# A change to a kernel

A Trainium2 kernel in Tile. Each change is traced through the code before it is run; then its result is given, and at the end why.

## The inputs

From the reference program:

~~~python
D_MODEL = 1024
BATCH = 1
SEQ = 512
DEPTH = 2
N_MIXERS = 2
N_A = (DEPTH + N_MIXERS - 1) // N_MIXERS
N_B = DEPTH // N_MIXERS
RWKV_HEAD = 64
RWKV_HEADS = D_MODEL // RWKV_HEAD
D_DECAY_LORA = max(32, int(round(1.8 * D_MODEL ** 0.5 / 32)) * 32)
D_AAA_LORA = max(32, int(round(1.8 * D_MODEL ** 0.5 / 32)) * 32)
D_MV_LORA = max(32, int(round(1.3 * D_MODEL ** 0.5 / 32)) * 32)
D_GATE_LORA = max(32, int(round(0.6 * D_MODEL ** 0.8 / 32)) * 32)
GN_EPS = RWKV_HEAD * 1e-5
ATT_HEADS = 16
ATT_HEAD_DIM = D_MODEL // ATT_HEADS
KV_LATENT = 128
IDX_HEADS = 8
IDX_DIM = 64
TOPK_MAX = 256
TOPK_DIV = 4
Q_BLOCK = 128
DSA_PROJ = ATT_HEADS * ATT_HEAD_DIM + KV_LATENT + IDX_HEADS * IDX_DIM + IDX_DIM + IDX_HEADS
REL_BUCKETS = 32
REL_MAX_DIST = 128
FFN_HIDDEN = -(-8 * D_MODEL // (3 * 256)) * 256
DEEPNORM_ALPHA = (2 * DEPTH) ** 0.25
DEEPNORM_BETA = (8 * DEPTH) ** -0.25
LN_EPS = 1e-5
DEPTH_2 = 1
D_CONV = D_MODEL // 2
CONV_WIDTH = 31
M_INNER = D_MODEL // 2
def setup_inputs(seed=0):
    out = dict(first_inputs(seed))
    for name, value in second_inputs(seed + 1).items():
        if name != "x":
            out[name + "_2"] = value
    return out
def setup_inputs(seed=0):
    import zlib
    import numpy as np
    out = dict(_drawn_inputs(seed))
    spreads = {}
    factors = {'rwkv_w1': 8.0,
     'rwkv_w2': 8.0,
     'rwkv_a1': 4.34,
     'rwkv_a2': 4.394,
     'rwkv_k_k': 8.0,
     'rwkv_k_a': 5.073,
     'rwkv_lnx_g': 8.0,
     'rwkv_lnx_b': 7.549,
     'dsa_kv_norm': 8.0,
     'b_ada_2': 3.035,
     'g_norm1_2': 8.0,
     'conv_dw_b_2': 8.0,
     'conv_ln_g_2': 8.0,
     'conv_ln_b_2': 8.0,
     'qk_conv_b_2': 8.0,
     'm_norm_g_2': 8.0,
     'g_norm2_2': 4.995,
     'b_rg_2': 8.0,
     'b_re_2': 7.502,
     'g_final_2': 2.756}
    for name, (base, spread) in spreads.items():
        noise = np.random.default_rng([zlib.crc32(name.encode()), seed]).standard_normal(out[name].shape)
        drawn = base * np.exp(spread * noise) if base else spread * noise
        out[name] = __import__('jax').numpy.asarray(drawn.astype(out[name].dtype))
    for name, factor in factors.items():
        out[name] = (out[name] * factor).astype(out[name].dtype)
    return out
~~~

## The kernel

This version passes the check below. Parts that the changes do not touch are left out, as marked.

~~~python
import math
import numpy as np
import concourse.bass as bass
import concourse.tile as tile
from contextlib import ExitStack
from concourse import mybir
F32 = mybir.dt.float32
F32R = mybir.dt.float32r
BF16 = mybir.dt.bfloat16
I32 = mybir.dt.int32
AF = mybir.ActivationFunctionType
OP = mybir.AluOpType
AX = mybir.AxisListType
PSUM = bass.MemoryType.PSUM
DRAM = bass.MemoryType.DRAM
T, D = 512, 1024
KT = D // 128
TT = T // 128
# ... lines 19 to 32 left out
def pack(inp):
    A = {k: np.asarray(v) for k, v in inp.items()}
    P = {}
# ... lines 36 to 95 left out
        P[n] = _stat(A[n + "_2"][0]).reshape(4, 2, 128, 512).transpose(0, 2, 1, 3).reshape(4, 128, 1024)
# ... lines 97 to 113 left out
    P["up"] = np.tile(np.where(le > 0, 0, 1e30).astype(np.float32), (1, 4))
# ... lines 115 to 119 left out
def build(tc, I, O, stop=None):
    nc = tc.nc
    V, S, G, PE, SP = nc.vector, nc.scalar, nc.gpsimd, nc.tensor, nc.sync
# ... lines 123 to 129 left out
    psA = st.enter_context(tc.tile_pool(name="psA", bufs=1, space=PSUM))
    dram = st.enter_context(tc.tile_pool(name="dr", bufs=1, space=DRAM))
    def ps(tag="B", bufs=4):
        return psA.tile([128, 512], F32, tag=tag, bufs=bufs, name="ps" + tag)
# ... lines 134 to 146 left out
    def ada(i, blks):
        steps = [(b, k) for b in blks for k in range(KT)]
        with tc.tile_pool(name="ada", bufs=1, side="right") as P:
            ws = []
            adar = P.tile([128, 256], F32, name="adar2")
            V.memset(adar, 0.0)
            def load():
                ws.append(P.tile([128, D], F32, tag="adaw", bufs=16, name="adaw"))
# ... lines 155 to 176 left out
    def ada_steps(todo):
        steps = [(i, b, h, k) for i, b in todo for h in range(2) for k in range(KT)]
        ws = []
        def load():
            i, b, h, k = steps[len(ws)]
            ws.append((E.xp or adap).tile([128, 512], F32, tag="adaw", bufs=3, name="adaw"))
# ... lines 183 to 200 left out
        last = None
        for n, (i, b, h, k) in enumerate(steps):
# ... lines 203 to 206 left out
                acc = (E.xp or adap).tile([128, 512], F32, tag="adac", bufs=2, name="adac")
# ... lines 208 to 215 left out
            if k == KT - 1:
                last = i, b, h, acc
            yield 1
        finish(*last)
    E = Ctx()
    E.xp = E.wx = None
    E.pool, E.raws = {}, []
    E.modd = modd
# ... lines 224 to 229 left out
    late = []
    def moe_in(run):
        run(moe_prepare(E))
        E.M.late = late
# ... lines 234 to 243 left out
        t = wp.tile([128, 1024], F32, tag="raw", bufs=raw, name="raw")
# ... lines 245 to 247 left out
            h, l = (wp.tile([128, 1024], F32R, tag=x, bufs=hl, name=x) for x in ("whi", "wlo"))
# ... lines 249 to 255 left out
        P = tc.tile_pool(name="wx", bufs=1)
# ... lines 257 to 261 left out
                return [E.xp.tile([128, 1024], F32R, tag=x, bufs=3, name=x) for x in ("whi", "wlo")]
            return [p.tile([128, 1024], F32R, tag=x, bufs=n, name=x) for x in ("xhi", "xlo")]
        E.wx = parts
# ... lines 265 to 268 left out
    def stream(srcs, depth=2):
        srcs, ready = list(srcs), []
        def get():
            while srcs and len(ready) <= depth:
                ready.append(wchunk(srcs.pop(0), E.xp))
            return ready.pop(0)
# ... lines 275 to 281 left out
    def first_products(srcs, le=V):
        ws = [wchunk(x, E.xp, le=le) for x in srcs]
# ... lines 284 to 297 left out
        E.pool[0] = G.tensor_tensor(mv[:, 2:3], mv[:, 1:2], mhalf, OP.pow)
# ... lines 299 to 302 left out
    def open_main():
# ... lines 304 to 306 left out
        E.xp = st.enter_context(tc.tile_pool(name="main", bufs=1, side="right"))
        E.hp = st.enter_context(tc.tile_pool(name="resid", bufs=1, side="right"))
        E.res = new_res()
        E.hh_close = st.enter_context(ExitStack())
        hp = E.hh_close.enter_context(tc.tile_pool(name="feat", bufs=1, side="right"))
        E.hh = hp.tile([128, KT, T], F32R, name="hh")
        E.hl = hp.tile([128, KT, T], F32R, name="hl")
    def new_res():
        return [E.hp.tile([128, 1032], F32, tag=f"res{i}", bufs=1, name=f"res{i}")[:, 0:D] for i in range(TT)]
    def rows(idx, scale, q=S):
        E.arow = E.xp.tile([128, D], F32, tag="arow", bufs=1, name="arow")
        E.brow = E.xp.tile([128, D], F32, tag="brow", bufs=1, name="brow")
# ... lines 319 to 322 left out
    def out_proj(lhs, nk, wname, gt, finish, last=3, stats=True, begun=None, parts=None):
# ... lines 324 to 326 left out
        after = []
# ... lines 328 to 367 left out
    def to_feat(i, xn, Ac, Bc, parts=True):
        ts = slice(128 * i, 128 * i + 128)
        hs = []
        for q in range(2):
            h = E.xp.tile([128, 4, 128], F32, tag="adac", bufs=2, name="hf")
            ks = slice(4 * q, 4 * q + 4)
            o = ps("B")
# ... lines 375 to 390 left out
        return [E.xp.tile([128, 512], F32, tag="adaw", bufs=3, name="xn") for _ in range(2)]
# ... lines 392 to 435 left out
    def ffn(i, idx, ab, early):
        with tc.tile_pool(name="ffn", bufs=1) as P:
            ah = P.tile([128, 22, T], F32R, name="ah")
            al = P.tile([128, 22, T], F32R, name="al")
            hs = [(E.hh[:, k], E.hl[:, k]) for k in range(KT)]
# ... lines 441 to 445 left out
                    p = ps("B")
# ... lines 447 to 455 left out
            gt = gt_row(i, 5, E.xp)
# ... lines 457 to 481 left out
def dsa(E):
    tc, nc, I, cst = E.tc, E.nc, E.I, E.cst
    V, S, G, PE, SP, ps, col, tap = E.V, E.S, E.G, E.PE, E.SP, E.ps, E.col, E.tap
    mm3, split, wchunk, ident, xp = E.mm3, E.split, E.wchunk, E.ident, E.xp
    MK = -3.0e38
    WIDE = 2
    hs = [(E.hh[:, k], E.hl[:, k]) for k in range(KT)]
    with tc.tile_pool(name="dsa", bufs=1) as P:
# ... lines 490 to 492 left out
            o = ps("B")
            mm3(o[:m], [((wh[:, 128 * k:128 * k + m], wl[:, 128 * k:128 * k + m]), hs[k]) for k in range(KT)])
            return o
        def tmp():
# ... lines 497 to 506 left out
        o = ps("B")
# ... lines 508 to 511 left out
        SP.dma_start(rbd, bass.AP(tensor=rb.tensor, offset=rb.offset + 127, ap=[rb.ap[0], [-1, 128], [1, 256]]))
# ... lines 513 to 519 left out
        o = ps("B")
# ... lines 521 to 560 left out
                o = ps("B")
# ... lines 562 to 625 left out
                o = ps("B")
# ... lines 627 to 645 left out
        def gathered(n):
# ... lines 647 to 653 left out
                oT = ps("B")
# ... lines 655 to 699 left out
    gt = E.gt_row(1, 2, xp)
# ... lines 701 to 707 left out
def mixer(E):
    tc, nc, I, cst = E.tc, E.nc, E.I, E.cst
    V, S, G, PE, SP, ps, col, tap = E.V, E.S, E.G, E.PE, E.SP, E.ps, E.col, E.tap
    mm3, split, wchunk, ident, xp = E.mm3, E.split, E.wchunk, E.ident, E.xp
    hs = [(E.hh[:, k], E.hl[:, k]) for k in range(KT)]
# ... lines 713 to 715 left out
    with ExitStack() as s0:
        P = s0.enter_context(tc.tile_pool(name="mx", bufs=1))
# ... lines 718 to 721 left out
        def proj(m=128):
            wh, wl = weights()
            o = ps("B")
            mm3(o[:m], [((wh[:, 128 * k:128 * k + m], wl[:, 128 * k:128 * k + m]), hs[k]) for k in range(KT)])
            return o
        def tmp():
# ... lines 728 to 731 left out
        r4 = [E.hp.tile([128, 1032], F32, tag=f"res{i}", bufs=1, name=f"vo{i}") for i in range(TT)]
# ... lines 733 to 754 left out
        def glu(j):
            oa = early[0] if j == 0 else early[2] if j == 1 else proj()
            ob = early[1] if j == 0 else proj()
            sb = tmp()
            S.activation(sb, ob, AF.Tanh, scale=0.5)
            up = P.tile([128, T + 30], F32, tag="up", bufs=4, name="up")
            G.memset(up[:, 0:30], 0.0)
            V.scalar_tensor_tensor(up[:, 30:], sb, 1.0, oa, OP.add, OP.mult)
            S.activation(yc[j], up[:, 0:T], AF.Identity, scale=cw[:, j, 0:1], bias=col("conv_dw_b", j))
            ups.append(up)
# ... lines 765 to 770 left out
        def taps(n):
            with tc.issue_after(E.lo.ins):
                for _ in range(n):
                    next(conv, 0)
        def values():
            for n in range(2):
                acc = [ps("A") for _ in range(TT)]
                for ch in range(4):
                    wh, wl = weights()
                    for u in range(2):
                        k = 2 * ch + u
                        us = slice(512 * u, 512 * u + 512)
                        for i in range(TT):
                            ts = slice(128 * i, 128 * i + 128)
                            PE.matmul(acc[i], hs[k][0][:, ts], wh[:, us], start=k == 0, stop=False)
                            PE.matmul(acc[i], hs[k][0][:, ts], wl[:, us], start=False, stop=False)
                            PE.matmul(acc[i], hs[k][1][:, ts], wh[:, us], start=False, stop=k == KT - 1)
# ... lines 788 to 796 left out
            mg = tmp()
# ... lines 798 to 801 left out
        def short(j):
            o = proj()
            up = P.tile([128, T + 3], F32, tag="qup", bufs=2, name="qup")
            G.memset(up[:, 0:3], 0.0)
            S.copy(up[:, 3:T + 3], o)
            a = tmp()
            S.activation(a, up[:, 0:T], AF.Copy, scale=qw[:, j, 0:1])
            for t in range(1, 4):
                V.scalar_tensor_tensor(a, up[:, t:t + T], qw[:, j, t:t + 1], a, OP.mult, OP.add)
            S.activation(qk[:, j], a, AF.Silu, bias=col("qk_conv_b", j))
            if j < 4:
                S.activation(qk[:, j], qk[:, j], AF.Copy, scale=128 ** -0.5)
        def gates(P):
# ... lines 815 to 829 left out
            V.tensor_tensor(f4, f4, lf, OP.subtract)
# ... lines 831 to 837 left out
            V.tensor_tensor(ga[0:4], li, bc, OP.subtract)
            mp = P.tile([4, 5], F32, name="mp")
            V.memset(mp, 0.0)
            for c in range(TT):
                ts = slice(128 * c, 128 * c + 128)
# ... lines 843 to 847 left out
            V.tensor_tensor(xv, Gv, mp[:, 0:4, None].to_broadcast([4, 4, 128]), OP.subtract)
# ... lines 849 to 853 left out
            V.tensor_tensor(z4.rearrange("p (c t) -> p c t", t=128), ga[0:4].rearrange("p (c t) -> p c t", t=128),
                            Gv[:, :, 127:128].to_broadcast([4, 4, 128]), OP.subtract)
            S.activation(ga[96:100], z4, AF.Exp)
            sc4 = P.tile([4, 4], F32, name="sc4")
            V.tensor_tensor(sc4, mp[:, 0:4], Gv[:, :, 127], OP.subtract)
# ... lines 859 to 863 left out
            o = ps("B")
            PE.matmul(o[:, 0:16], ones[0:4], scd.rearrange("p c h -> p (c h)"), start=True, stop=True)
            S.copy(scb, o[:, 0:16])
            o = ps("B")
# ... lines 868 to 874 left out
        with tc.tile_pool(name="mx1", bufs=1) as P1:
            gt = gates(P1)
            next(gt)
            for _ in values():
                taps(6)
            for j in short_order:
                short(j)
                taps(2)
                if j == 2:
                    for _ in gt:
                        pass
        P2 = s0.enter_context(tc.tile_pool(name="mx2", bufs=1))
# ... lines 887 to 889 left out
        SP.dma_start(upm, I["up"])
        C = P2.tile([128, 4, 129], F32, name="C")
        exs, hxs = [None] * TT, [None] * TT
        def tok(c):
            return slice(128 * c, 128 * c + 128)
        def scores(c):
            ts = tok(c)
            o = ps("B")
# ... lines 898 to 901 left out
            for h in range(4):
                V.tensor_scalar(ex[:, h], o[:, 128 * h:128 * h + 128], gc[:, c, h:h + 1], 0.0, OP.subtract, OP.max)
            S.activation(ex, ex, AF.Exp, scale=-1.0)
            o = ps("B")
# ... lines 906 to 908 left out
        def state(c):
# ... lines 910 to 912 left out
            for p in range(2):
# ... lines 914 to 923 left out
                for e in range(2):
                    h = 2 * p + e
                    S.activation(hx[:, h], on[:, 129 * e:129 * e + 129], AF.Copy, scale=gc[:, c, 32 + h:33 + h])
                V.tensor_tensor(hx[:, 2 * p:2 * p + 2], iv, hx[:, 2 * p:2 * p + 2], OP.add)
            if c < TT - 1:
                o = ps("B")
# ... lines 930 to 961 left out
            for h in range(4):
                V.tensor_scalar(hm[:, h], hx[:, h, 0:128], mv[:, h, 0:1], rsd[:, h:h + 1], OP.subtract, OP.mult)
            V.tensor_tensor(hm, hm, v4(og[c]), OP.mult)
        def turned(c):
            ts = tok(c)
            o = ps("B")
            for h in range(4):
                PE.transpose(o[:, 128 * h:128 * h + 128], exs[c][:, h], ident)
            S.copy(mh[:, :, ts], v4(o))
            V.tensor_tensor(ml[:, :, ts], v4(o), mh[:, :, ts].bitcast(F32), OP.subtract)
# ... lines 972 to 977 left out
        for c in range(1, TT):
            scores(c)
            gate_a(2 * c - 1)
            turned(c - 1)
# ... lines 982 to 984 left out
        turned(3)
        u4 = [E.hp.tile([128, 1032], F32, tag=f"res{i}", bufs=1, name=f"u{i}")[:, 0:1024].bitcast(F32R) for i in range(4)]
        us = [(u[:, 0:512], u[:, 512:1024]) for u in u4]
        def conv_norm():
            o = ps("B")
# ... lines 990 to 994 left out
            for j in range(4):
                sq.append(P.tile([128, T + 30], F32, tag="up", bufs=4, name="sq")[:, 0:T])
                S.activation(sq[j], yc[j], AF.Square)
            yield 1
            o = ps("B")
            for j in range(4):
                PE.matmul(o, ones, sq[j], start=j == 0, stop=j == 3)
            rs = P.tile([128, T + 30], F32, tag="up", bufs=4, name="rs")[:, 0:T]
# ... lines 1003 to 1012 left out
                o = ps("B")
# ... lines 1014 to 1026 left out
        E.res = E.new_res()
        for i in range(TT):
            SP.dma_start(E.res[i], xd[i])
        ms = [(mh[:, k], ml[:, k]) for k in range(4)]
        for b in range(4):
            for j, o in fm4(b, ms):
                V.scalar_tensor_tensor(sgb[:, j], sgb[:, j], 1.0, o, OP.add, OP.mult)
                V.tensor_tensor(sgb[:, j], sgb[:, j], sga[:, j], OP.add)
                S.activation(E.hh[:, j], sgb[:, j], AF.Copy, scale=0.5)
                V.scalar_tensor_tensor(E.hl[:, j], sgb[:, j], 0.5, E.hh[:, j].bitcast(F32), OP.mult, OP.subtract)
        tap("t_m", sgb)
        gt = E.gt_row(2, 2, xp)
        Ac, Bc = E.rms_cols("g_norm2", 3)
        s0.close()
        E.moe_in(lambda keep: E.out_proj(lambda k: (E.hh[:, k], E.hl[:, k]), 8, "mx_wo", gt,
                                         lambda t: E.post_rms(t, Ac, Bc, keep), last=4, stats=False, parts=E.M.room))
SLOTS = 64
EXTRA = 1
ROOM = 7
def moe_prepare(E):
    tc, nc, I, cst = E.tc, E.nc, E.I, E.cst
    V, S, G, PE, SP, ps, col, tap = E.V, E.S, E.G, E.PE, E.SP, E.ps, E.col, E.tap
    xp, ident = E.xp, E.ident
    P = E.moe_pool = E.st.enter_context(tc.tile_pool(name="moe", bufs=1))
    M = E.M = Ctx()
    M.blocks = -(-T // SLOTS)
    wr = P.tile([128, KT, 36], F32, name="wr")
# ... lines 1054 to 1058 left out
    M.ltb = P.tile([128, 256], BF16, name="ltb")
    V.tensor_copy(M.ltb, lt)
    it128 = P.tile([128, 128], F32, name="it128")
    G.iota(it128, pattern=[[1, 128]], base=0, channel_multiplier=0, allow_small_or_imprecise_dtypes=True)
    it64 = P.tile([128, 2, 64], F32, name="it64")
    G.iota(it64, pattern=[[0, 2], [1, 64]], base=0, channel_multiplier=0, allow_small_or_imprecise_dtypes=True)
    it64 = it64.rearrange("p a b -> p (a b)")
    idc = P.tile([128, 2, TT, 2], F32, name="idc")
    idi = P.tile([128, 2, TT, 2], I32, name="idi")
    G.iota(idi, pattern=[[0, 2], [256, TT], [1, 2]], base=1, channel_multiplier=2)
    V.tensor_scalar(idi[:, 0], idi[:, 0], 31, None, OP.bitwise_and)
    V.tensor_tensor(idi[:, 1], idi[:, 1], idi[:, 0], OP.subtract)
    V.tensor_copy(idc, idi)
    ar = E.gt_row(2, 4, xp, "arow")
    G.tensor_scalar(ar, ar, 1.0, 1.0, OP.add, OP.mult)
    g2 = xp.tile([128, D], F32, tag="raw", bufs=RAW, name="g2r")
    S.dma_start(g2, I["rows"][27:28].to_broadcast([128, D]))
    G.tensor_tensor(ar, ar, g2, OP.mult)
# ... lines 1077 to 1086 stand in the diff
    le = P.tile([128, TT, 32], F32, name="le")
    m = P.tile([128, 3, TT], F32, name="m")
    M.tab = None
    M.gathered = []
    def places(b, o):
        for i in range(TT):
            eq = P.tile([128, 2, 128], BF16, tag="eq", bufs=4, name="eq")
            with tc.issue_after(M.routed.ins) if b else ExitStack():
                V.scalar_tensor_tensor(eq, it64[:, None].to_broadcast([128, 2, 128]), float(SLOTS * b),
                                       M.pos[:, i, :, None].to_broadcast([128, 2, 128]), OP.add, OP.is_equal)
            for k in range(2):
                PE.matmul(o[:, 0:64], eq[:, k], M.ids[:, i, k], start=i == 0 and k == 0, stop=i == TT - 1 and k == 1)
    def entries(o):
        f = P.tile([128, 32], F32, tag="entf", bufs=2, name="entf")
        n = P.tile([128, 32], I32, tag="enti", bufs=2, name="enti")
# ... lines 1102 to 1107 left out
    M.places, M.entries = places, entries
    def room():
        t = P.tile([128, 2048], F32, tag="mraw", bufs=ROOM, name="mraw").bitcast(F32R)
        return t[:, 0:1024], t[:, 1024:2048]
    M.room = room
    def keep(i, xn, h):
        t = xp.tile([128, D], F32, tag="raw", bufs=RAW, name="htok")
        for q in range(2):
            f = slice(512 * q, 512 * q + 512)
            G.tensor_tensor(t[:, f], xn[q], ar[:, f], OP.mult)
        V.tensor_tensor(t, t, br2, OP.add)
        M.kept = G.dma_start(M.hd[128 * i:128 * i + 128], t)
        o = ps("B")
        for k in range(KT):
            PE.matmul(o[0:36, 0:128], wr[:, k], h[k // 4][:, k % 4], start=k == 0, stop=k == KT - 1)
        l0 = P.tile([128, 128], F32, tag="l0", bufs=2, name="l0")
        S.copy(l0[0:36], o[0:36, 0:128])
        o = ps("B")
# ... lines 1126 to 1131 left out
    def w(n, tag):
        return P.tile([128, TT, n], F32, tag=tag, bufs=1, name=tag)
    def each(x, n):
        return x[:, :, None].to_broadcast([128, TT, n])
    def first(hot, x, m, n):
        e = w(n, f"eq{n}")
        V.tensor_tensor(e, x, each(m, n), OP.is_equal)
# ... lines 1139 to 1141 left out
        V.tensor_tensor(hot, e, each(j, n), OP.is_equal)
    def route():
# ... lines 1144 to 1146 left out
        V.tensor_scalar(gh, gh, 1.0, 1e30, OP.subtract, OP.mult)
# ... lines 1148 to 1150 left out
        first(M.oh[:, :, 0], le, m[:, 1], 32)
        l2 = w(32, "l2")
        V.scalar_tensor_tensor(l2, M.oh[:, :, 0], -2e30, le, OP.mult, OP.add)
        V.tensor_reduce(m[:, 2], l2, AX.X, OP.max)
        first(M.oh[:, :, 1], l2, m[:, 2], 32)
        V.tensor_tensor(M.ob, M.oh[:, :, 0], M.oh[:, :, 1], OP.add)
        for q in range(2):
            V.tensor_tensor(M.ids[:, :, :, 32 * q:32 * q + 32], M.oh, idc[:, q, :, :, None].to_broadcast([128, TT, 2, 32]), OP.mult)
        o = ps("B")
# ... lines 1160 to 1164 left out
        V.tensor_tensor(t, M.oh, o[:, 0:128].rearrange("p (i e) -> p i e", e=32)[:, :, None].to_broadcast([128, TT, 2, 32]), OP.mult)
        V.tensor_reduce(M.pos, t, AX.X, OP.add)
        M.tab = ps("B")
        places(0, M.tab)
    def weights():
        f = P.tile([128, 4, TT], F32, name="wf")
        e = w(4, "we4")
        V.tensor_tensor(e, lg[:, :, 0:4], each(m[:, 0], 4), OP.subtract)
        S.activation(e, e, AF.Exp)
        V.tensor_reduce(f[:, 0], e, AX.X, OP.add)
        e = w(32, "we")
        V.tensor_tensor(e, le, each(m[:, 1], 32), OP.subtract)
        S.activation(e, e, AF.Exp)
        V.tensor_reduce(f[:, 1], e, AX.X, OP.add)
        V.tensor_tensor(f[:, 2], m[:, 2], m[:, 1], OP.subtract)
        V.memset(M.wt[:, :, 0], 1.0)
        S.activation(M.wt[:, :, 1], f[:, 2], AF.Exp)
        V.reciprocal(f[:, 0:2], f[:, 0:2])
        V.tensor_tensor(M.wt, M.wt, each(f[:, 1], 2), OP.mult)
        V.tensor_tensor(f[:, 3], M.wt[:, :, 0], M.wt[:, :, 1], OP.add)
# ... lines 1185 to 1190 stand in the diff
    V, S, G, PE, SP, ps, col, tap = E.V, E.S, E.G, E.PE, E.SP, E.ps, E.col, E.tap
    xp, ident, P, M = E.xp, E.ident, E.moe_pool, E.M
    sl = P.tile([128, 32], I32, name="sl")
# ... lines 1194 to 1208 stand in the diff
        p, n = wbuf[chunk.n % len(wbuf)]
        chunk.n += 1
        t = p.tile([128, 2048], F32, tag="mraw", bufs=n, name="mraw")
        SP.dma_start(t, src)
        return t
    chunk.n = 0
    def gather(tok):
        xg = xp.tile([128, D], F32, tag="raw", bufs=RAW, name="xg")
        with tc.issue_after(M.gathered[1].ins) if len(M.gathered) > 1 else ExitStack():
            G.memset(xg[0:SLOTS], 0.0)
        M.gathered.append(G.indirect_dma_start(out=xg[0:SLOTS], out_offset=None, in_=M.hd,
                                               in_offset=bass.IndirectOffsetOnAxis(ap=tok[0:SLOTS], axis=0), bounds_check=T - 1, oob_is_err=False))
        return xg
    def turned(xg):
# ... lines 1223 to 1229 stand in the diff
        o = ps("A")
        for c in range(2):
            ws = [chunk(w(c)) for w in (wg, wu)]
            for kk in range(4):
                k = 4 * c + kk
                for h in range(2):
                    PE.matmul(o[64 * h:64 * h + 64], x[:, k], ws[h][:, 512 * kk:512 * kk + 512], start=k == 0, stop=k == KT - 1,
                              tile_position=(0, 64 * h))
        a = xp.tile([128, 512], F32, tag="ptmp", bufs=2, name="ptmp")[0:64]
# ... lines 1239 to 1245 stand in the diff
        aT = P.tile([128, 4, 64], F32, tag="aT", bufs=2, name="aT")
        S.copy(aT, o[:, 0:256].rearrange("p (k t) -> p k t", t=64))
        oy = ps("A")
        for c in range(2):
            w = chunk(wd(c))
            for u in range(2):
                k = 2 * c + u
                for n in range(2):
# ... lines 1254 to 1268 stand in the diff
            PE.matmul(o[:, 0:32], M.ltb[:, 128:256], M.ob[:, q], start=q == 0, stop=q == TT - 1)
        ex = P.tile([128, 32], F32, name="ex")
        t = P.tile([128, 32], F32, name="ex2")
        V.tensor_scalar(ex, o[:, 0:32], SLOTS + 0.5, None, OP.is_gt)
        for b in range(2, M.blocks):
            V.tensor_scalar(t, o[:, 0:32], b * SLOTS + 0.5, None, OP.is_gt)
# ... lines 1275 to 1278 left out
        G.iota(pc, pattern=[[0, 1]], base=0, channel_multiplier=1, allow_small_or_imprecise_dtypes=True)
# ... lines 1280 to 1284 left out
        V.tensor_tensor(bl[:, 1:2], pc, bl[:, 1:2], OP.subtract)
        V.tensor_scalar(bl[:, 2:3], ce[:, 31:32], float(EXTRA), 0.0, OP.subtract, OP.max)
        V.tensor_scalar(bl[:, 0:1], bl[:, 0:1], 31.0, None, OP.min)
        V.tensor_scalar(bl[:, 1:2], bl[:, 1:2], float(M.blocks - 2), None, OP.min)
        bi = P.tile([128, 3], I32, name="bi")
        V.tensor_copy(bi, bl)
        br = P.tile([1, 48], I32, name="blr")
        bd = E.dram.tile([16, 3], I32, name="bd")
# ... lines 1293 to 1295 left out
        for b in range(1, M.blocks):
            o = ps("B")
# ... lines 1298 to 1300 left out
    def extra(b):
        e = nc.values_load(br[0:1, 3 * b:3 * b + 1] if isinstance(b, int) else br[0:1, bass.ds(3 * b + 3 * EXTRA, 1)],
                           engines=[mybir.EngineType.SP], min_val=0, max_val=31)
        r = nc.values_load(br[0:1, 3 * b + 1:3 * b + 2] if isinstance(b, int) else br[0:1, bass.ds(3 * b + 3 * EXTRA + 1, 1)],
                           engines=[mybir.EngineType.SP], min_val=0, max_val=M.blocks - 2)
        s2 = P.tile([128, 1], I32, tag="s2", bufs=EXTRA, name="s2")
        SP.dma_start(s2, M.stab[bass.ds(r, 1), :, bass.ds(e, 1)].rearrange("r p e -> p (r e)"))
# ... lines 1308 to 1336 stand in the diff
        S.activation(t[:, D:2 * D], x, AF.Square, accum_out=ss[:, 0:1])
        G.tensor_scalar(ss[:, 0:1], ss[:, 0:1], 1.0 / D, 1e-6, OP.mult, OP.add)
        G.tensor_tensor(ss[:, 1:2], ss[:, 0:1], E.mhalf, OP.pow)
        if i == 0:
            S.activation(t[:, D:2 * D], x, AF.Copy, scale=ss[:, 1:2])
        for q in range(2):
            f = slice(512 * q, 512 * q + 512)
            if i == 0:
                G.tensor_tensor(t[:, f], t[:, D + 512 * q:D + 512 * q + 512], gf[:, f], OP.mult)
            else:
                V.scalar_tensor_tensor(t[:, f], x[:, f], ss[:, 1:2], gf[:, f], OP.mult, OP.mult)
            if i == TT - 1:
                S.dma_start(E.O["out"][0, 128 * i:128 * i + 128, f], t[:, f])
        if i < TT - 1:
            S.dma_start(E.O["out"][0, 128 * i:128 * i + 128], t[:, 0:D])
    E.hh_close.close()
    s2 = ExitStack()
    P2 = s2.enter_context(tc.tile_pool(name="moe2", bufs=1, side="right"))
    wbuf = [(P, ROOM)] * ROOM + [(P2, 4)] * 4
    over = overflow()
    xg = [gather(tk[:, 0:1]), gather(tk[:, 1:2])]
    xs = turned(xg[0])
    gt, gb = (P.tile([128, 512], F32, name=x) for x in ("gt2", "gb2"))
    for h in range(2):
        f, r = slice(512 * h, 512 * h + 512), slice(64 * h, 64 * h + 64)
# ... lines 1362 to 1429 stand in the diff
    V, S, G, PE, SP, ps, col, tap = E.V, E.S, E.G, E.PE, E.SP, E.ps, E.col, E.tap
    mm3, split, wchunk = E.mm3, E.split, E.wchunk
    kap = math.exp(-0.5)
    E.ada(0, (0, 1))
    A1 = cst.tile([128, 8], F32, name="A1")
    V.tensor_scalar(A1, E.mcol[0][:, 8:16], 1.0, None, OP.add)
    s0 = ExitStack()
# ... lines 1437 to 1448 left out
    sgd = E.dram.tile([2, 128, T], F32, name="sgd")
    s0b = ExitStack()
    P0b = s0b.enter_context(tc.tile_pool(name="rw0b", bufs=1))
    K = P0b.tile([128, 8, T], F32, name="K")
    rwr = ExitStack()
# ... lines 1454 to 1456 left out
    rwl = ExitStack()
    with tc.tile_pool(name="rw1", bufs=1) as P1:
# ... lines 1459 to 1461 left out
        PL = rwl.enter_context(tc.tile_pool(name="rwl", bufs=1))
        l1 = PL.tile([128, 8, 288], F32, name="l1")
        for k in range(KT):
            SP.dma_start(hx[:, k, 1:], I["xT"][:, k])
# ... lines 1466 to 1471 left out
        def shifted_parts(p):
            hl = []
            for k in range(KT):
# ... lines 1475 to 1478 left out
                hl.append((h, l))
            return hl
        with rwl:
# ... lines 1482 to 1484 left out
            for k in range(KT):
                S.activation(hx[:, k, 1:], hx[:, k, 1:], AF.Identity, scale=A1[:, k:k + 1], bias=E.mcol[0][:, k:k + 1])
                (G if k % 2 else V).tensor_tensor(xx[:, k], hx[:, k, :T], hx[:, k, 1:], OP.subtract)
                xw, xa, xg = shifted(3, k), shifted(4, k), shifted(5, k)
                f = dict(start=k == 0, stop=k == KT - 1)
# ... lines 1490 to 1493 left out
            tf = PL.tile([128, T], F32, name="tf")
            S.activation(tf[0:64], pw[0:64], AF.Tanh)
            S.copy(tf[64:128], pw[64:128])
            split(lr, lrl, tf)
            for i, (pp, n) in enumerate(((pg, 128), (pg2, 32))):
# ... lines 1499 to 1515 left out
            o = ps("B")
# ... lines 1517 to 1522 left out
        for p in (1, 0):
            hl = shifted_parts(p)
            for j in range(8):
                wh, wl = weights(I["w_rkv"][p, j], j % 2)
                o = ps("B")
                mm3(o, [((wh[:, 128 * k:128 * k + 128], wl[:, 128 * k:128 * k + 128]), hl[k]) for k in range(KT)])
# ... lines 1529 to 1541 left out
                    o = ps("B")
# ... lines 1543 to 1551 left out
    P2 = s0b.enter_context(tc.tile_pool(name="rw2", bufs=1))
    B = P2.tile([128, 8, T], F32, name="B")
# ... lines 1554 to 1558 left out
    atd = [E.dram.tile([128, 4, 8, 128], F32, name=f"atd{i}") for i in range(2)]
    tsc = [[E.dram.tile([4, 4, 8, 32, 32], F32, name=f"tsc{i}{u}") for u in range(2)] for i in range(2)]
    def tok(c):
        return slice(128 * c, 128 * c + 128)
    def v4(o):
        return o.rearrange("p (a b) -> p a b", b=128)
    P4 = s0b.enter_context(tc.tile_pool(name="rw4", bufs=1))
    def substitution(b):
        Dg = P4.tile([128, 32, 32], F32, tag="Dg", bufs=1, name="Dg")
        for q in range(16):
            bs = slice(32 * (q % 4), 32 * (q % 4) + 32)
            SP.dma_start(Dg[8 * q:8 * q + 8], atd[b][bs, q // 4, :, bs].rearrange("s h t -> h s t"))
        Td = P4.tile([128, 32, 32], F32, tag="Td", bufs=1, name="Td")
        tmp = P4.tile([128, 1024], F32, tag="tmp", bufs=1, name="tmp")
        V.memset(Td, 0.0)
        V.memset(Td.rearrange("p a b -> p (a b)")[:, ::33], 1.0)
        for s in range(31):
            n, m = 31 - s, s + 1
            tv = tmp[:, :n * m].rearrange("p (t j) -> p t j", j=m)
# ... lines 1578 to 1581 left out
        Tf = P4.tile([128, 32, 32], F32, tag="Dg", bufs=1, name="Tf")
# ... lines 1583 to 1585 left out
    def steps(b, n, after=None):
        with tc.issue_after(after.ins) if after else ExitStack():
# ... lines 1588 to 1591 left out
    def values(n, w):
# ... lines 1593 to 1595 left out
        for u in range(4):
            k = 4 * a + u
            us = slice(256 * u, 256 * u + 256)
            for i in range(TT):
                o, ts = acc[i // 2][:, 256 * (i % 2):256 * (i % 2) + 256], slice(128 * i, 128 * i + 128)
# ... lines 1601 to 1603 left out
                PE.matmul(o, hl[k][1][:, ts], w[0][:, us], start=False, stop=k == KT - 1 and i % 2 == 1)
# ... lines 1605 to 1607 left out
    with tc.tile_pool(name="rw3", bufs=1) as P3:
# ... lines 1609 to 1612 left out
        def tt(tag, bufs=2):
# ... lines 1614 to 1616 left out
        def prep(j):
            js = slice(128 * j, 128 * j + 128)
            o = []
            for q in (slice(0, 64), slice(64, 128)):
                o.append(ps("B"))
                for i, (a, b) in enumerate(((wah, lr), (wah, lrl), (wal, lr))):
                    PE.matmul(o[-1], a[q, js], b[q], start=i == 0, stop=i == 2)
            sw, aj = (Vt[:, i, T * (j % 2):T * (j % 2) + T] for i in range(2))
            S.activation(sw, o[0], AF.Tanh, scale=0.5, bias=w0h[:, j:j + 1])
            S.activation(sw, sw, AF.Copy, scale=0.5, bias=0.5)
# ... lines 1627 to 1630 left out
            V.tensor_tensor_scan(C, rm, sw, 0.0, OP.mult, OP.add)
# ... lines 1632 to 1634 left out
            for u, f in enumerate((kap, -kap)):
                S.activation(cb[:, u], CC[:, j, :, 0], AF.Copy, scale=f)
# ... lines 1637 to 1647 left out
            o = ps("B")
# ... lines 1649 to 1651 left out
        def decayed(j, EP, EM):
# ... lines 1653 to 1656 left out
            V.scalar_tensor_tensor(EM, pr, 2.0, EM, OP.subtract, OP.mult)
            V.scalar_tensor_tensor(B[:, j], B[:, j], -0.5, EM, OP.mult, OP.mult)
            V.scalar_tensor_tensor(K[:, j], K[:, j], -1.0, EM, OP.mult, OP.mult)
        def pairs(j):
            o = [ps("B"), ps("B")]
            for c in range(4):
                for e in range(2):
                    f = slice(64 * e, 64 * e + 64)
# ... lines 1665 to 1680 left out
        V.tensor_tensor(PA, CC[:, :, 0:3, 1], CC[:, :, 0:3, 0], OP.subtract)
        V.tensor_tensor(PA, PA, CC[:, :, 1:4, 0], OP.add)
        S.activation(PA, PA, AF.Exp, scale=-kap)
# ... lines 1684 to 1694 left out
    sm = ExitStack()
# ... lines 1696 to 1698 left out
    def merges(b):
        AT = PM.tile([128, 4, 8, 128], F32, tag="AT", bufs=1, name="AT")
        SP.dma_start(AT, atd[b])
        def prods(w, jobs):
            os = [ps("B") for _ in jobs]
            for h in range(8):
                for o, (out, inp, f) in zip(os, jobs):
                    PE.matmul(o[out, w * h:w * h + w], *f(h), start=True, stop=True, tile_position=(inp.start, out.start))
            return [o[out, 0:8 * w].rearrange("p (h x) -> p h x", x=w) for o, (out, _, _) in zip(os, jobs)]
# ... lines 1708 to 1711 left out
        def loads(c):
            for q in range(4):
                bs = slice(32 * q, 32 * q + 32)
                SP.dma_start(Tt[c][bs, :, bs], tsc[b][1][c, q].rearrange("h s t -> s h t"))
                if q < 3:
                    f = slice(32 * (q % 2), 32 * (q % 2) + 32)
                    SP.dma_start(Tn[bs, c, :, f], tsc[b][0][c, q].rearrange("h s t -> s h t"))
        now = [(slice(64 * g, 64 * g + 32), slice(64 * g + 32, 64 * g + 64)) for g in range(2)]
        l64, h64 = slice(0, 64), slice(64, 128)
        loads(0)
        before = None
        for c in range(5):
            jobs = []
            if c < 4:
# ... lines 1726 to 1729 left out
                for (lo, hi), o in zip(now, prods(32, [below(c, Y, *q) for q in now])):
# ... lines 1731 to 1733 left out
                for (lo, hi), p in zip(now, o):
# ... lines 1735 to 1737 left out
                jobs.append(below(c, Y64, l64, h64))
            if before:
                jobs.append(right(*before, l64, h64))
# ... lines 1741 to 1743 left out
            if before:
                last = V.tensor_copy(Tt[before[0]][l64, :, h64], o[-1])
            before = c, Y64
            E.fill(1)
            if c:
                yield last
    def inner(c, hf):
        tr = []
        for n, X in (("bT", B), ("kT", K)):
            if c == 3:
                continue
            o = ps("B")
            for p in range(4):
                PE.transpose(o[:, 128 * p:128 * p + 128], X[:, 4 * hf + p, tok(c)], E.ident)
            t = P5.tile([128, 4, 128], F32, tag=n, bufs=2, name=n)
            S.copy(t, v4(o))
            tr.append(t)
        gs = []
        for p in range(4):
            j = 4 * hf + p
            o = [ps("B"), ps("B")]
            for X, q, f in ((K, slice(0, 2), slice(0, 256)), (B, slice(1, 2), slice(256, 384))):
                for e in range(2):
                    r = slice(64 * e, 64 * e + 64)
                    PE.matmul(o[e][:, f], X[r, j, tok(c)], RA[r, j, q, tok(c)], start=True, stop=True)
            for e in range(2):
                t = P5.tile([128, 3, 128], F32, tag="gs", bufs=16, name="gs")
                V.tensor_tensor(t, o[e][:, 0:384].rearrange("p (a t) -> p a t", t=128), mk, OP.mult)
                gs.append(t)
        return tr, gs
    def chain(c, hf, pre, St):
# ... lines 1775 to 1777 left out
        for p in range(4):
            if c:
                PE.matmul(o[:, 128 * p:128 * p + 128], KK[:, 4 * hf + p, tok(c)], St[:, p], start=True, stop=False)
            for e in range(2):
                f = slice(128 * p + 64 * e, 128 * p + 64 * e + 64)
# ... lines 1783 to 1791 left out
        if c < 3:
            bT, kT = tr
            o = ps("A")
            for p in range(4):
                f = slice(128 * p, 128 * p + 128)
# ... lines 1797 to 1808 left out
        for p in range(4):
            if c:
                PE.matmul(o[:, 128 * p:128 * p + 128], R[:, 4 * hf + p, tok(c)], St[:, p], start=True, stop=False)
            for e in range(2):
                f = slice(128 * p + 64 * e, 128 * p + 64 * e + 64)
# ... lines 1814 to 1820 left out
        V.tensor_tensor(yc, yv, m[:, :, 0:1].to_broadcast([128, 8, 64]), OP.subtract)
# ... lines 1822 to 1829 left out
        vv = vt.rearrange("p (h x) -> p h x", x=64)
        E.vv = G.tensor_tensor(vv, vv, bsc[:, c, 8 * hf:8 * hf + 8, None].to_broadcast([128, 8, 64]), OP.mult)
# ... lines 1832 to 1834 left out
    def gate_parts():
        g2, sg = [], []
        for i, n in enumerate((128, 32)):
            for src, res, w in ((I["lora2"][1 + i, 0:n], g2, D), (sgd[i, 0:n], sg, T)):
                t = P4.tile([128, D], F32, tag="tmp", bufs=1, name="raw")[:n, 0:w]
# ... lines 1840 to 1842 left out
                res.append((h, l))
        gr, gb = (P4.tile([128, D], F32, tag=x, bufs=1, name=x) for x in ("Dg", "Td"))
# ... lines 1845 to 1847 left out
    def gated(c, n, g2, sg, gr, gb):
        ts, ns, js = tok(c), slice(512 * n, 512 * n + 512), slice(4 * n, 4 * n + 4)
# ... lines 1850 to 1853 left out
        o = ps("B")
        mm3(o, [((sg[u][0][:, ts], sg[u][1][:, ts]), (g2[u][0][:, ns], g2[u][1][:, ns])) for u in range(2)])
        V.tensor_tensor(z, z, v4(o), OP.mult)
        o = ps("B")
# ... lines 1858 to 1861 left out
    nxt = [inner(*order[0]), inner(*order[1])]
# ... lines 1863 to 1866 left out
    at = [0, 0, 1, 3, 0, 0, 0, 0]
# ... lines 1868 to 1870 left out
    for n, (c, hf) in enumerate(order):
# ... lines 1872 to 1876 left out
        if n < 6:
            nxt.append(inner(*order[n + 2]))
        if n == 3:
            sm.close()
            PG = s0b.enter_context(tc.tile_pool(name="rw6", bufs=1, side="right"))
            parts = gate_parts()
# ... lines 1883 to 1895 stand in the diff
    for q, x, y in ((0, 0, 2), (1, 0, 2), (0, 2, 4), (1, 2, 3)):
        ks, ts = slice(4 * q, 4 * q + 4), slice(128 * x, 128 * y)
        split(E.hh[:, ks, ts], E.hl[:, ks, ts], KK[:, ks, ts])
    split(E.hh[:, 4:8, tok(3)], E.hl[:, 4:8, tok(3)], last)
    s0.close()
    def residual():
        with tc.issue_after(E.raws[2].ins):
            E.gt = E.gt_row(0, 2, E.xp, bias=("arow", 1), q=SP)
        with tc.issue_after(E.raws[7].ins):
            E.rows(0, ALPHA, SP)
        for i in range(TT):
            with tc.issue_after(E.raws[3 + i].ins):
                SP.dma_start(E.res[i], I["x"][:, i])
            G.tensor_scalar(E.res[i], E.res[i], ALPHA, 0.0, OP.mult, OP.add)
    Ac, Bc = E.ab_cols(0, 0, 3)
    close = E.more_weights()
    E.out_proj(lambda k: (E.hh[:, k], E.hl[:, k]), 8, "rwkv_wo", None, lambda t: E.post_ln(t, Ac, Bc), last=4, begun=residual)
# ... lines 1913 to 1920 left out
    arrays, I = {}, {}
    for name, a in pack(inputs).items():
        arrays[f"in_{name}_dram"] = a
        I[name] = nc.dram_tensor(f"in_{name}_dram", a.shape, mybir.dt.from_np(a.dtype), kind="ExternalInput").ap()
# ... lines 1925 to 1929 left out
~~~

## The check

Each version is built for the chip and then run in the instruction-level simulator with its race detector on. The run must end, and the outputs must be finite and agree with the reference within bounds. A version can fail by a data race, a semaphore race, a deadlock, NaN or inf, wrong values, a read of memory that it has not written, or a refusal by the build. The simulator fills memory that was never written with NaN and refuses most reads of bytes that still belong to an earlier tile. Tile gives a tile its slot at its first write; tiles of one tag take their slots in the order in which the code first writes them, while other ready work may be reordered; a deadlock over slots is found when the kernel is built.

## Change 1, to the kernel above

~~~diff
--- before.py
+++ after.py
@@ -1077,10 +1077,10 @@
     br2 = E.gt_row(2, 3, xp, "brow")
     M.hd = E.dram.tile([T, D], F32, name="hd")
     M.stab = E.dram.tile([M.blocks - 1, 128, 32], I32, name="stab")
-    M.yb = E.yb
     M.pos = P.tile([128, TT, 2], F32, name="pos")
     M.ids = P.tile([128, TT, 2, 64], BF16, name="ids")
     M.wt = P.tile([128, TT, 2], F32, name="wt")
+    M.we = P.tile([128, TT, 32], F32, name="wex")
     M.oh = P.tile([128, TT, 2, 32], F32, name="oh")
     M.ob = P.tile([128, TT, 32], BF16, name="ob")
     lg = P.tile([128, TT, 36], F32, name="lg")
@@ -1185,6 +1185,10 @@
         V.reciprocal(f[:, 3], f[:, 3])
         V.tensor_tensor(M.wt, M.wt, each(f[:, 3], 2), OP.mult)
         V.tensor_tensor(M.wt, M.wt, each(f[:, 0], 2), OP.mult)
+        e = w(32, "we")
+        V.tensor_tensor(M.we, M.oh[:, :, 0], each(M.wt[:, :, 0], 32), OP.mult)
+        V.tensor_tensor(e, M.oh[:, :, 1], each(M.wt[:, :, 1], 32), OP.mult)
+        V.tensor_tensor(M.we, M.we, e, OP.add)
     return keep
 def moe(E):
     tc, nc, I, cst = E.tc, E.nc, E.I, E.cst
@@ -1194,15 +1198,6 @@
     V.tensor_copy(sl, M.entries(M.tab))
     tk = P.tile([128, 32], I32, name="tk")
     routed = M.routed = V.tensor_scalar(tk, sl, 1, None, OP.logical_shift_right)
-    up = P.tile([128, 32], I32, name="uph")
-    G.iota(up, pattern=[[0, 32]], base=0, channel_multiplier=1)
-    V.tensor_scalar(up, up, 6, None, OP.logical_shift_right)
-    def twice(s, n, name, bufs):
-        h = P.tile([128, n], I32, tag=name, bufs=bufs, name=name)
-        V.tensor_scalar(h, s, 1, None, OP.logical_shift_left)
-        V.tensor_tensor(h, h, up[:, 0:n], OP.add)
-        return h
-    hs = twice(sl, 32, "hs", 1)
     gf = xp.tile([128, D], F32, tag="arow", bufs=1, name="gf")
     S.dma_start(gf, I["rows"][26:27].to_broadcast([128, D]))
     def chunk(src):
@@ -1223,7 +1218,7 @@
         o = ps("B")
         for k in range(KT):
             PE.transpose(o[:, 64 * k:64 * k + 64], xg[0:SLOTS, 128 * k:128 * k + 128], ident[0:SLOTS, 0:SLOTS])
-        x = P.tile([128, KT, 64], F32, tag="xT", bufs=2, name="xT")
+        x = xp.tile([128, D], F32R, tag="whi", bufs=3, name="xT").bitcast(F32)[:, 0:512].rearrange("p (k t) -> p k t", t=64)
         S.copy(x, o.rearrange("p (k t) -> p k t", t=64))
         return x
     def inner(wg, wu, x):
@@ -1239,7 +1234,7 @@
         S.activation(a, o[0:64], AF.Silu)
         V.tensor_tensor(a, a, o[64:128], OP.mult)
         return a
-    def outer(wd, a, place, sw=None):
+    def outer(wd, a):
         o = ps("B")
         for u in range(4):
             PE.transpose(o[:, 64 * u:64 * u + 64], a[:, 128 * u:128 * u + 128], ident[0:64, 0:64])
@@ -1254,15 +1249,12 @@
                     f = slice(512 * (2 * u + n), 512 * (2 * u + n) + 512)
                     PE.matmul(oy[64 * n:64 * n + 64], aT[:, k], w[:, f], start=k == 0, stop=k == 3, tile_position=(0, 64 * n))
         y = P.tile([128, 512], F32, tag="y", bufs=2, name="y")
-        if sw is not None:
-            yh, yl = [xp.tile([128, D], F32R, tag=x, bufs=3, name=x)[:, 0:512] for x in ("whi", "wlo")]
-            V.scalar_tensor_tensor(y, oy, sw, gt, OP.mult, OP.mult)
-            S.copy(yh, y)
-            V.tensor_tensor(yl, y, yh.bitcast(F32), OP.subtract)
-            return yh, yl
         V.tensor_tensor(y, oy, gt, OP.mult)
-        G.indirect_dma_start(out=M.yb, out_offset=bass.IndirectOffsetOnAxis(ap=place, axis=0), in_=y,
-                             in_offset=None, bounds_check=4 * T - 1, oob_is_err=False)
+        t = xp.tile([128, D], F32R, tag="wlo", bufs=3, name="ys")
+        yh, yl = t[:, 0:512], t[:, 512:1024]
+        S.copy(yh, y)
+        V.tensor_tensor(yl, y, yh.bitcast(F32), OP.subtract)
+        return yh, yl
     def overflow():
         o = ps("B")
         for q in range(TT):
@@ -1308,29 +1300,24 @@
         t2 = P.tile([128, 1], I32, tag="t2", bufs=EXTRA, name="t2")
         V.tensor_scalar(t2, s2, 1, None, OP.logical_shift_right)
         ws = [(lambda c, n=n: I["moe_" + n][bass.ds(e, 1), c].rearrange("o p x -> (o p) x")) for n in ("gate", "up", "down")]
-        return ws, t2, s2
-    def slots(s, t, after=None):
-        w = P.tile([128, 1], F32, tag="sw", bufs=2, name="sw")
-        G.memset(w, 0.0)
-        with tc.issue_after(after.ins) if after else ExitStack():
-            G.indirect_dma_start(out=w, out_offset=None, in_=M.wd,
-                                 in_offset=bass.IndirectOffsetOnAxis(ap=s, axis=0), bounds_check=2 * T - 1, oob_is_err=False)
+        wc = P.tile([128, TT], F32, tag="wc", bufs=EXTRA, name="wc")
+        SP.dma_start(wc, M.wed[:, :, bass.ds(e, 1)].rearrange("p i e -> p (i e)"))
+        return ws, t2, wc
+    def hot(t):
         tf = P.tile([128, 1], F32, tag="stf", bufs=2, name="stf")
         V.tensor_copy(tf, t)
-        hot = xp.tile([128, T], F32, tag="adac", bufs=2, name="hot").bitcast(F32R)
-        V.tensor_scalar(hot, it, tf, None, OP.is_equal)
-        return w, hot
-    def added(i, n, ys):
-        o = ps("AB"[n])
-        f, r = slice(512 * n, 512 * n + 512), slice(64 * n, 64 * n + 64)
-        for b, ((yh, yl), hot) in enumerate(ys):
-            h = hot[r, 128 * i:128 * i + 128]
-            with tc.issue_after(added.last.ins) if b and added.last else ExitStack():
-                PE.matmul(o, h, yh[r], start=b == 0, stop=False)
-                m = PE.matmul(o, h, yl[r], start=False, stop=b == len(ys) - 1)
-        added.last = m
-        V.tensor_tensor(E.res[i][:, f], E.res[i][:, f], o, OP.add)
-    added.last = None
+        h = xp.tile([128, T], F32, tag="adac", bufs=2, name="hot").bitcast(F32R)
+        V.tensor_scalar(h, it, tf, None, OP.is_equal)
+        return h
+    def added(i, ys, h, wc):
+        o = [ps("B"), ps("B")]
+        for y, f in zip(ys, (True, False)):
+            for n in range(2):
+                r = slice(64 * n, 64 * n + 64)
+                PE.matmul(o[n], h[r, 128 * i:128 * i + 128], y[r], start=f, stop=not f)
+        for n in range(2):
+            f = slice(512 * n, 512 * n + 512)
+            V.scalar_tensor_tensor(E.res[i][:, f], o[n], wc[:, i:i + 1], E.res[i][:, f], OP.mult, OP.add)
     def final(i, t):
         x = E.res[i]
         ss = xp.tile([128, 4], F32, tag=f"mv{i}", bufs=1, name="ss")
@@ -1362,68 +1349,56 @@
         S.dma_start(gt[r], E.modd[2][5:6, f].to_broadcast([64, 512]))
         S.dma_start(gb[r], I["rows"][25:26, f].to_broadcast([64, 512]))
     G.tensor_tensor(gt, gt, gb, OP.add)
+    it = xp.tile([128, T], F32, tag="adaw", bufs=3, name="it")
+    G.iota(it, pattern=[[1, T]], base=0, channel_multiplier=0, allow_small_or_imprecise_dtypes=True)
     def first(e):
-        return ([lambda c, n=n: I["moe_" + n][e, c] for n in ("gate", "up", "down")], tk[:, e:e + 1], hs[:, e:e + 1])
+        return ([lambda c, n=n: I["moe_" + n][e, c] for n in ("gate", "up", "down")], tk[:, e:e + 1], M.we[:, :, e])
     NB = 32 + EXTRA
     blocks = [first(e) for e in range(30)]
     prev = None
-    last = {}
-    for e in range(NB + 1):
+    for e in range(NB + 2):
         if e < NB:
             (wg, wu, _), _, _ = blocks[e]
             a = inner(wg, wu, xs)
             if e == 26:
                 for b in range(EXTRA):
-                    ws, t2, s2b = extra(b)
-                    blocks.append((ws, t2, twice(s2b, 1, "hs2", EXTRA)))
+                    blocks.append(extra(b))
                 blocks += [first(30), first(31)]
             if e < NB - 1:
                 xs = turned(xg[(e + 1) % 2])
             if e < NB - 2:
                 xg[e % 2] = gather(blocks[e + 2][1])
-        if e > 0:
-            w, hot = last.get(e - 1, (None, None))
-            y = outer(blocks[e - 1][0][2], prev, blocks[e - 1][2], w)
-            if w is not None:
-                last[e - 1] = y, hot
+        if e == 1:
+            for f in filter(None, M.late):
+                with tc.issue_after(routed.ins):
+                    f()
+            M.wed = E.dram.tile([128, TT, 32], F32, name="wed")
+            S.dma_start(M.wed, M.we)
+        if 0 < e <= NB:
+            if e > 1:
+                h = hot(blocks[e - 2][1])
+                for i in range(TT):
+                    added(i, ya, h, blocks[e - 2][2])
+            ya = outer(blocks[e - 1][0][2], prev)
         prev = a
         if e > 1:
             br = next(over, None) or br
-        if e == 4:
-            for f in filter(None, M.late):
-                with tc.issue_after(routed.ins):
-                    f()
-            M.wd = E.dram.tile([2 * T, 1], F32, name="wd")
-            S.dma_start(M.wd.rearrange("(i p k) o -> p i (k o)", p=128, k=2), M.wt)
-        if e == NB - 6:
-            it = xp.tile([128, T], F32, tag="adaw", bufs=3, name="it")
-            G.iota(it, pattern=[[1, T]], base=0, channel_multiplier=0, allow_small_or_imprecise_dtypes=True)
-            last = {NB - 32 + b: slots(sl[:, b:b + 1], tk[:, b:b + 1], M.gathered[-1]) for b in (30, 31)}
-    yy = [p.tile([128, 2048], F32, tag="mraw", bufs=n, name="yy") for p, n in wbuf[:TT]]
-    for i in range(TT):
-        SP.dma_start(yy[i], M.yb.rearrange("(i p k) d -> i p (k d)", p=128, k=4)[i])
-        for k in range(2):
-            y = yy[i][:, D * k:D * k + D]
-            if k == 0:
-                S.activation(y, y, AF.Copy, scale=M.wt[:, i, k:k + 1])
-                G.tensor_tensor(E.res[i], E.res[i], y, OP.add)
-            else:
-                V.scalar_tensor_tensor(E.res[i], y, M.wt[:, i, k:k + 1], E.res[i], OP.mult, OP.add)
-    for i in range(TT):
-        for n in range(2):
-            added(i, n, [last[NB - 2], last[NB - 1]])
-        final(i, yy[i])
+        if e == NB + 1:
+            h = hot(blocks[NB - 1][1])
+            for i in range(TT):
+                added(i, ya, h, blocks[NB - 1][2])
+                p, n = wbuf[i]
+                final(i, p.tile([128, 2048], F32, tag="mraw", bufs=n, name="yy"))
     s2.close()
     wbuf = [(P, ROOM)] * ROOM
     M.gathered = []
     nb = nc.values_load(br[0:1, 2:3], min_val=0, max_val=15 - EXTRA)
     with tc.For_i(0, nb) as b:
-        (wg, wu, wd), t2, s2 = extra(b)
-        w, hot = slots(s2, t2)
-        y = outer(wd, inner(wg, wu, turned(gather(t2))), None, w)
+        (wg, wu, wd), t2, wc = extra(b)
+        y = outer(wd, inner(wg, wu, turned(gather(t2))))
+        h = hot(t2)
         for i in range(TT):
-            for n in range(2):
-                added(i, n, [(y, hot)])
+            added(i, y, h, wc)
             final(i, P.tile([128, 2048], F32, tag="mraw", bufs=ROOM, name="yy"))
 def rwkv(E):
     tc, nc, I, cst = E.tc, E.nc, E.I, E.cst
@@ -1883,13 +1858,6 @@
         for i, q in gates.get(n, ()):
             S.copy(KK[:, 4 * q:4 * q + 4, tok(i)], gated(i, q, *parts))
         E.fill(8 if n < 5 else 0)
-        if n == 4:
-            E.yb = E.dram.tile([4 * T, 512], F32, name="yb")
-            z = P4.tile([128, D], F32, tag="tmp", bufs=1, name="zero")
-            with tc.issue_after(E.vv.ins):
-                G.memset(z, 0.0)
-            for i in range(2 * TT):
-                SP.dma_start(E.yb.rearrange("(i p h) d -> i p (h d)", p=128, h=2)[i], z)
     last = gated(3, 1, *parts)
     s0b.close()
     E.open_main()
~~~

### Trace

1. The diff, hunk by hunk.
- `moe_prepare` drops `M.yb` and adds `M.we` [128,4,32] F32, 512 B per partition, in pool `moe`.
- `weights()` gains a second `w(32, "we")` tile (tag `we`, bufs=1) and three VectorE ops that fill `M.we`.
- `moe` loses `uph`, `twice` and `hs`.
- `turned` moves `x` from tag `xT` to `xp` tag `whi`, bufs=3.
- `outer` loses its scatter and always returns `yh, yl`, the halves of one `wlo` tile.
- `extra` returns `wc` [128,4], loaded from DRAM `M.wed`. `slots` becomes `hot` (tags `stf`, `adac`).
- `added` uses two `B` banks and a scalar multiply-add into `E.res[i]`.
- The main loop runs to NB+2. `it` is built before it, and late work plus `M.wed` move to e==1. The `yb` readback goes, and `final` takes fresh `mraw` tiles.
- The `For_i` body follows suit. `rwkv` drops the creation and zeroing of `E.yb`.

2. `M.we`: `V.tensor_tensor(M.we, M.oh[:, :, 0], each(M.wt[:, :, 0], 32), OP.mult)` has inputs [128,4,32] and `x[:, :, None].to_broadcast([128, TT, n])`, so shapes agree. The k=1 term goes to `e` and is added. Column e of token (i,p) is its weight for expert e, or 0. The ops follow the last scaling of `M.wt`. The earlier `we` tile was last read by `V.tensor_reduce(f[:, 1], e, ...)`, which precedes the new first write, so one slot suffices.

3. Who writes `M.we` before its first read? `weights()` is called either in the omitted part of `keep` or through `M.late`; its call is not printed. `keep` runs inside `E.moe_in`, before `moe`. The late list runs at e==1, directly before `S.dma_start(M.wed, M.we)`. The first multiply by a column is at e==2, in `added(i, ya, h, blocks[0][2])`. Both possibilities precede both reads. The late list also precedes the first accumulation into `E.res`.

4. `turned`: the tile is [128,1024] F32R, bitcast to F32 and cut to 512 columns = 8 x 64. `S.copy` writes F32 and `PE.matmul(..., x[:, k], ws[h]...)` reads F32, the dtype of the chunk. Nothing reads it as F32R. Live `x` tiles: one in use by `inner(e)` and one written for e+1, so two of three slots. No other new `whi` user appears. That closes.

5. `outer`: `t` on `wlo` holds `yh` in columns 0..511 and `yl` in 512..1023. `yh` is written as F32R by `S.copy`, then `yl = y - yh`. At trip e, `added` for block e-2 reads the old `ya` before `outer` writes block e-1, so at most two `wlo` tiles live against three slots.

6. Loop by hand, NB = 33.
- e=0: `inner` block 0, `turned(xg[1])`, gather block 2.
- e=1: `inner` 1, late, `M.wed`, `outer` 0.
- e=2: `inner` 2, `added` 0, `outer` 1.
- e=26: `extra(0)` is appended at index 30, then experts 30 and 31 at 31 and 32, making 33 blocks. The later gather of block 28 is in range.
- e=31 gathers nothing, since `e < NB - 2` is false; its `turned` uses block 32's `xg`, gathered at e=30.
- e=33: `added` 31, `outer` 32 with `prev` from `inner` 32.
- e=34: `hot(blocks[32][1])`, `added` and `final` for i=0..3.
Every block is added exactly once.

7. Are double additions possible where the old scatter merely rewrote a row? With no overflow, the extra block clamps its expert to 31. The code around the prefix counts is partly omitted. `V.tensor_tensor(bl[:, 1:2], pc, bl[:, 1:2], OP.subtract)` with zero earlier overflow blocks gives r = 0, meaning block 1 of expert 31, which is empty when nothing overflows. `nb` comes from max(count - EXTRA, 0), so the dynamic loop covers only real blocks. The old extra path for loop blocks also accumulated. No printed line gives a duplicate.

8. One-hot matrix: does it reach the right partitions for n=1? `it64` has pattern `[[0, 2], [1, 64]]`, so the slot tables repeat on partitions 64..127. `h[64:128]` then holds the same tokens as `h[0:64]`, and `y[64:128]` holds output columns 512..1023, matching `PE.matmul(oy[64 * n:64 * n + 64], ...)`. An empty slot is out of the gather's bounds or zeroed by `G.memset(xg[0:SLOTS], 0.0)`, so its `y` is finite zero; whatever its index, it adds nothing.

9. `added` on PSUM: i=0 takes two `B` banks, i=1 the other two, i=2 the first two after release. Each bank sees one `start=True` with `yh` and one `stop=True` with `yl`. Could different row tiles meet in one bank? n=0 uses partitions 0..63 and bank `o[0]`, n=1 uses 64..127 and bank `o[1]`. The Trainium skill's PSUM page warns about two row tiles in one bank. Reuse of a bank across row tiles must pass the VectorE read of `o[n]`, which waits for its matmuls. Each group's `first_mm` clears only its own bank.

10. `V.scalar_tensor_tensor(E.res[i][:, f], o[n], wc[:, i:i + 1], E.res[i][:, f], ...)` has one PSUM tensor, one SBUF tensor and a [128,1] F32 pointer. Only one tensor input comes from PSUM, as the same page demands, and all operands start at partition 0. `wc` with column stride 32 yields a valid [128,1] operand.

11. Slots for `it`, `hot` and `B`. `it` occupies one `adaw` slot of three for good. Normalised rows take two, so even if late work holds or allocates a pair, three are enough; what the late list holds is not printed. `hot` has two `adac` slots and one live use. `B`: `overflow` shows one tile at a time, `turned` and `outer` one each, `added` two, all freed by later reads that need nothing newer. Added `issue_after` edges point only to `routed`, which is earlier. No cycle appears.

12. `wc` load: `M.wed[:, :, bass.ds(e, 1)].rearrange("p i e -> p (i e)")` joins i (stride 32, count 4) with a count-1 dimension. Is such a join formed? The passing `"o p x -> (o p) x"` on `moe_*` joins a count-1 dimension whose stride also does not fit, so unit dimensions are tolerated there; a trailing one is a small doubt. The destination is [128,4] and the source 512 runs of 4 bytes. The DMA page says that a strided last dimension lowers to one descriptor per element. e is loaded for SP and the DMA is on SP, range 0..31. `M.wed` is written at e==1, read at e==26 and in the loop, through a tracked DRAM tile. `wc` has one slot, written at e=26, last read at e=32, and rewritten only in `For_i`.

13. `final`: its first use of `t` is `S.activation(t[:, D:2 * D], x, AF.Square, ...)`, a write, and t[:, f] is written before output. Dropping the `yy` load leaves no unwritten read. For i it follows all adds to `E.res[i]`.

14. Removed names: `hs`, `twice`, `M.wd`, `M.yb` and `E.yb` have no printed readers left. `E.vv` is only unused. In pool `moe`, 4096 B of `xT` leave and about 0.6 KiB arrive, so space shrinks; `whi` and `wlo` keep size and count.

15. Weighing: no certain fault was met. The riskiest new access is the strided `wc` load from `M.wed` with a dynamic index. Its data are closed by the e==1 write before the e==26 read, and its form by the tolerated unit dimension. Remaining doubt lies in the late list, whose contents are not printed, sharing `adaw`. The forecast is that the version passes.

Verdict before the run: it passes the check (chance of passing: 80 in 100).

### Result

The version passed the check.

## Why change 1 passed

A near version deadlocked:

~~~text
DeadlockException: Deadlock detected!
Tile eq_16701 (needed by I-16702, InstTensorScalarPtr from kernel.py::1095) is waiting for a slot of tag 'eq' (without tag= or offset=, a tile's tag is its name) of pool 'moe' (bufs=4); all of that tag's slots are held by eq_16571, eq_16575, eq_16579, eq_16583.
Tile stf_16899 (needed by I-16900, InstTensorCopy from kernel.py::1308) is waiting for a slot of tag 'stf' (without tag= or offset=, a tile's tag is its name) of pool 'moe' (bufs=2); all of that tag's slots are held by stf_16639, stf_16769.
[cut]
~~~

From that version to this one:

~~~diff
--- before.py
+++ after.py
@@ -1081,5 +1081,5 @@
     M.ids = P.tile([128, TT, 2, 64], BF16, name="ids")
     M.wt = P.tile([128, TT, 2], F32, name="wt")
-    M.we = P.tile([128, TT, 32], F32, name="we")
+    M.we = P.tile([128, TT, 32], F32, name="wex")
     M.oh = P.tile([128, TT, 2, 32], F32, name="oh")
     M.ob = P.tile([128, TT, 32], BF16, name="ob")
~~~

The riskiest place is the tag of `M.we`. The message states the rule: without `tag=` or `offset=`, a tile's tag is its name. `M.we = P.tile([128, TT, 32], F32, name="wex")` therefore has tag `wex` with one slot in pool `moe`. The scratch tiles from `e = w(32, "we")` use tag `we`, also with one slot in that pool.

The near version differs only in `name="we"`, which put `M.we` on the scratch tag. The first scratch tile is released after `V.tensor_reduce(f[:, 1], e, AX.X, OP.add)`, and then `V.tensor_tensor(M.we, M.oh[:, :, 0], ...)` takes the slot. The next write, to the new `e`, needs that same slot. `M.we` cannot release it before `V.tensor_tensor(M.we, M.we, e, OP.add)` and its later readers, and that add needs `e`. This is a cycle.

The printed message names `eq_16701` and `stf_16899` and is then cut. These are likely work piled up behind the blocked VectorE write. No `we` entry is visible, but the name is the only line that differs. With `wex` the second scratch tile waits only for the first.

On a chip. No chip run of this version is shown, and a pass in the simulator leaves that open.

The trace in hindsight. The forecast was right. Step 2 was the deciding place, but it only compared the two scratch tiles, "so one slot suffices", and never checked the tag of `M.we`; the deciding risk stayed unexamined.

Step 8 is false in "whatever its index, it adds nothing": an index inside `bounds_check=T - 1` gathers a real row over the memset, so `y` need not be zero. The entries code is left out.

Step 14's "about 0.6 KiB arrive" is too high: 512 + 16 = 528 B before padding, against 4096 B of `xT` leaving.

Steps 3, 7 and 11 rested partly on left-out lines. The result settles, for this check, the unit-dimension join and load of step 12 and the `adaw` slots of step 11.

To carry over. When a change adds a long-lived tile without a tag to a pool, compare its name with every explicit tag used in that pool, helper-made scratch included: a match on a one-slot tag deadlocks if the long-lived tile still needs the scratch tile written after it.
